# A change to a kernel

A Trainium2 kernel in raw Bass. Each change is traced through the code before it is run; then its result is given, and at the end why.

## The inputs

From the reference program:

~~~python
D_MODEL = 1024
BATCH = 1
SEQ = 256
DEPTH = 2
DEC_BATCH = 8
DEC_SEQ = 4
PAST_LEN = 2048
PAGE_SIZE = 128
D_MIX = 2 * D_MODEL
D_POOL = D_MIX // 4
POOL_WINDOWS = (2, 4, 8, 16)
POOL_GROUPS = len(POOL_WINDOWS)
POOL_GROUP = D_POOL // POOL_GROUPS
POOL_BUF = max(POOL_WINDOWS) - 1
D_SSM = D_MIX - D_POOL
HEAD_DIM = 64
N_HEADS = D_SSM // HEAD_DIM
N_GROUPS = 4
HEADS_PER_GROUP = N_HEADS // N_GROUPS
D_STATE = 128
CONV_W = 4
CHUNK = 128
D_XBC = D_SSM + 2 * N_GROUPS * D_STATE
D_IN_PROJ = D_POOL + D_SSM + D_XBC + N_HEADS
D_FF = 2816
N_EXPERTS = 8
TOP_K = 2
D_FF_EXPERT = 2816
N_DENSE = (DEPTH + 1) // 2
N_MOE = DEPTH // 2
ALPHA = (2.0 * DEPTH) ** 0.25
BETA = (8.0 * DEPTH) ** -0.25
LN_EPS = 1e-5
RMS_EPS = 1e-6
kernel_name = "pool_ssd_hybrid_decode_step"
~~~

The reference program's inputs, by name, type and shape:

~~~text
x_prompt: float32 [1, 256, 1024]
x_sample: float32 [8, 4, 1024]
state_pool: float32 [2, 8, 15, 512]
state_conv: float32 [2, 8, 3, 2560]
state_ssm: float32 [2, 8, 24, 64, 128]
w_in: float32 [2, 1024, 4632]
conv_w: float32 [2, 4, 2560]
conv_b: float32 [2, 2560]
dt_bias: float32 [2, 24]
A_log: float32 [2, 24]
D_skip: float32 [2, 24]
ssm_norm_w: float32 [2, 1536]
pool_w: float32 [2, 4, 128, 128]
pool_scale: float32 [2, 512]
w_out: float32 [2, 2048, 1024]
ln1_g: float32 [2, 1024]
ln1_b: float32 [2, 1024]
ln2_g: float32 [2, 1024]
ln2_b: float32 [2, 1024]
ffn_w_gate: float32 [1, 1024, 2816]
ffn_w_up: float32 [1, 1024, 2816]
ffn_w_down: float32 [1, 2816, 1024]
router_w: float32 [1, 1024, 8]
router_b: float32 [1, 8]
moe_w_gate: float32 [1, 8, 1024, 2816]
moe_w_up: float32 [1, 8, 1024, 2816]
moe_w_down: float32 [1, 8, 2816, 1024]
~~~

## The kernel

This version passes the check below. Parts that the changes do not touch are left out, as marked.

~~~python
from contextlib import ExitStack
import numpy as np
import concourse.bass as bass
from concourse import mybir
F32 = mybir.dt.float32
F32R = mybir.dt.float32r
I32 = mybir.dt.int32
ALU = mybir.AluOpType
ACT = mybir.ActivationFunctionType
AX = mybir.AxisListType
P = 128
D = 1024
SEQ = 256
NB, DL = 8, 4
NS = NB * DL
T = SEQ + NS
KD = D // P
D_POOL, D_SSM, N_STATE, N_GRP, NH, HD = 512, 1536, 128, 4, 24, 64
D_XBC = D_SSM + 2 * N_GRP * N_STATE
D_IN = D_POOL + D_SSM + D_XBC + NH
# ... lines 21 to 34 left out
HG = NH // N_GRP
# ... lines 36 to 86 left out
def shape_constants():
# ... lines 88 to 91 left out
    same = (i[:, None] // DL == i[None, :] // DL) & (i[:, None] < NS) & (i[None, :] < NS)
# ... lines 93 to 102 left out
    c[:NS, C_VAL + 2] = 1.0
# ... lines 104 to 115 left out
class Count:
    def __init__(self, sem):
        self.sem, self.n, self.it, self.per = sem, 0, 0, 0
    def value(self):
        return self.n + self.per * self.it if self.per else self.n
    def loop(self, it, per, times):
        return _Loop(self, it, per, times)
# ... lines 123 to 136 left out
class Order:
    def __init__(self, engine, sem):
        self.engine, self.own, self.last = engine, Count(sem), None
    def did(self, ins, event=None):
        c = event or self.own
        ins.then_inc(c.sem, 1)
        c.n += 1
        self.last = c
        return ins
    def sync(self):
        self.engine.wait_ge(self.last.sem, self.last.value())
def trunk(nc, x_prompt, x_sample, state_pool, state_conv, state_ssm, w_in, conv_w, conv_b, dt_bias, A_log, D_skip,
# ... lines 149 to 151 left out
    with ExitStack() as ctx:
# ... lines 153 to 160 left out
        def sem(name):
            if name not in sems:
                sems[name] = ctx.enter_context(nc.semaphore(name))
            return sems[name]
# ... lines 165 to 185 left out
        bias_h = [m.take(f"bias_h{l}", [P, NH]) for l in range(DEPTH)]
        alog = [m.take(f"alog{l}", [P, NH]) for l in range(DEPTH)]
        dsk = [m.take(f"dsk{l}", [P, ST]) for l in range(DEPTH)]
        dskb = [m.take(f"dskb{l}", [P, NH]) for l in range(DEPTH)]
        wdt = [m.take(f"wdt{l}", [P, KD, NH]) for l in range(DEPTH)]
# ... lines 191 to 193 left out
        dts = {n: m.take("dt_" + n, [P, 3, NH]) for n in
               ("v", "a", "e", "s", "s2", "p", "dt", "dtA", "cum", "tot", "ew", "etot")}
        expA = m.take("expA", [P, NH])
# ... lines 197 to 199 left out
        selc = m.take("selc", [P, NH], F32R)
# ... lines 201 to 220 left out
        ecp = m.take("ecp", [P, ST, P + NS])
# ... lines 222 to 229 left out
        xdt = m.take("xdt", [P, D_SSM])
# ... lines 231 to 233 left out
        yst = [m3.take(f"yst{i}", [NS, GT * P]) for i in range(2)]
# ... lines 235 to 238 left out
        wx = m.take("wx", [P, D_SSM])
# ... lines 240 to 246 left out
        calone = m.take("calone", [P, NB * (NS + DL)])
# ... lines 248 to 322 left out
        def zero(out, n, m_=P):
            nc.tensor.matmul(out, zer[:, 0:m_], zer[:, 0:1].to_broadcast([P, n]), start=True, stop=False, skip_group_check=True)
# ... lines 325 to 340 left out
        def _(sp):
# ... lines 342 to 344 left out
            sp.dma_start(xin[0:NS, 2, :], x_sample.rearrange("b t d -> (b t) d")).then_inc(q, 16)
            def small_parameters():
# ... lines 347 to 352 left out
                for l in range(DEPTH):
# ... lines 354 to 360 left out
                    first(bias_h[l][:, :], dt_bias[l:l + 1, :].to_broadcast([P, NH]))
                    first(alog[l][:, :], A_log[l:l + 1, :].to_broadcast([P, NH]))
                    first(dskb[l][:, :], D_skip[l:l + 1, :].to_broadcast([P, NH]))
                    first(wdt[l][:, :, :], wv[l][:, :, D_IN - NH:D_IN])
                first(rw[:, :, :], router_w[0].rearrange("(k p) e -> p k e", p=P))
                first(rb[:, :], router_b[0:1, :].to_broadcast([P, NE]))
# ... lines 367 to 374 left out
                    load(Unit(b + j), 256, wv[l][:, :, XCOL + 256 * j:XCOL + 256 * j + 256])
                if l == 0:
                    small_parameters()
                with sp.Fori(0, 2) as i:
                    for j in range(3):
                        load(Unit(b + 3 + j, i, 3), 256, wv[l][:, :, bass.ds(XCOL + 256 * (3 + j) + 768 * i, 256)])
                load(Unit(b + 9), 256, wv[l][:, :, XCOL + 2304:XCOL + 2560])
                for j in range(2):
                    load(Unit(b + 10 + j), 256, wv[l][:, :, 256 * j:256 * j + 256])
                with sp.Fori(0, 2) as i:
                    for j in range(3):
                        load(Unit(b + 12 + j, i, 3), 256, wv[l][:, :, bass.ds(D_POOL + 256 * j + 768 * i, 256)])
                b += U_WIN
                for j in range(U_WOUT):
                    if j == RING:
                        sp.wait_ge(sem("tail_stored"), 64 * (l + 1))
                        for t in range(ST):
                            if t >= 3:
                                sp.wait_ge(sem(f"state_out{t % 3}"), 16 * (4 * l + t // 3))
                            sp.dma_start(h0[t % 3][:, :, :],
                                         state_ssm[l].rearrange("b h p n -> (h p) b n")[P * t:P * t + P])\
                                .then_inc(sem(f"state_in{t % 3}"), 16)
                    load(Unit(b + j), D, ov[l][:, 2 * j:2 * j + 2, :])
                b += U_WOUT
                if l == 0:
                    with sp.Fori(0, 3) as i:
                        for j in range(6):
                            load(Unit(b + j, i, 6), 256,
                                 (gv, uv)[j % 2][:, :, bass.ds(768 * i + 256 * (j // 2), 256)])
                    for j in range(18, U_GU):
                        load(Unit(b + j), 256, (gv, uv)[j % 2][:, :, 256 * (j // 2):256 * (j // 2) + 256])
                    b += U_GU
                    with sp.Fori(0, 3) as i:
                        for j in range(3):
                            load(Unit(b + j, i, 3), D, dv[:, bass.ds(2 * j + 6 * i, 2), :])
                    for j in range(9, U_DN):
                        load(Unit(b + j), D, dv[:, 2 * j:2 * j + 2, :])
            def expert(j, u, e):
                kind, c, h = EXPERT[j]
                f0, w = FCH[c]
                if isinstance(e, int):
                    e = slice(e, e + 1)
                else:
                    e = bass.ds(e, 1)
                if kind == "d":
                    src = (edv[e, :, f0 // P:f0 // P + 4, 512 * h:512 * h + 512] if h < 2 else
                           edv[e, :, f0 // P:f0 // P + 2, :])
                    load(u, 512 if h < 2 else D, src.rearrange("e p k c -> p (e k) c"))
                else:
                    v = egv if kind == "g" else euv
                    src = v[e, :, 4 * h:4 * h + 4, f0:f0 + w] if h < 2 else v[e, :, :, f0:f0 + w]
                    load(u, w, src.rearrange("e p k c -> p (e k) c"))
            with sp.Fori(0, NE) as e:
                for j in range(U_EXP):
                    expert(j, Unit(U_MOE + j, e, U_EXP), e)
            for j in range(AHEAD):
                expert(j, Unit(U_MOE + NE * U_EXP + j), 0)
            sp.wait_ge(sem("count_ready"), 1)
            over = sp.value_load(cnti[0:1, 0:1], min_val=0, max_val=T)
            with sp.If(over > P):
                for r in range(2):
                    b = U_MOE + NE * U_EXP * (1 + r)
                    with sp.Fori(0, NE - 1) as e:
                        for j in range(AHEAD, U_EXP + AHEAD):
                            expert(j % U_EXP, Unit(b + j, e, U_EXP), e + j // U_EXP)
                    for j in range(AHEAD, U_EXP + AHEAD):
                        expert(j % U_EXP, Unit(b + (NE - 1) * U_EXP + j), (NE - 1 + j // U_EXP) % NE)
            for a in range(3):
                sp.wait_ge(sem("out_ready"), a + 1)
                if a < 2:
                    sp.dma_start(y_prompt[0, P * a:P * a + P, :], acc[:, a, :]).then_inc(sem("y_stored"), 16)
                else:
                    sp.dma_start(y_sample.rearrange("b t d -> (b t) d"), acc[0:NS, 2, :])\
                      .then_inc(sem("y_stored"), 16)
            sp.wait_ge(sem("y_stored"), 48)
        def tile_out(l, n):
            return TILE_BANKS + 2 * U_WIN * l + n
        @block.gpsimd
        def _(pool):
            ev = Order(pool, sem("pool_did"))
# ... lines 455 to 461 stand in the diff
            blkm = Count(sem("bblk_ready"))
            for l in range(DEPTH):
                if l:
                    pool.wait_ge(sem("mix_ready"), 5 * l)
                else:
                    for t in (calone[:, :], cumT[:, :], cumTh[:, :].bitcast(F32), cumTl[:, :].bitcast(F32)):
                        ev.did(nc.gpsimd.memset(t, 0.0))
                    ev.did(nc.gpsimd.memset(zer[:, :].bitcast(F32), 0.0), mem)
                pool.dma_start(histc[:, :], state_conv[l].rearrange("b k c -> (b k) c")).then_inc(sem("hist_in"), 16)
                pool.dma_start(histp[:, :], state_pool[l].rearrange("b k c -> (b k) c")).then_inc(sem("hist_in"), 16)
                if l:
                    pool.wait_ge(sem("plo_done"), N_GRP)
                    pool.dma_start(plw[:, :, :], pool_w[l].rearrange("g c d -> c g d")).then_inc(sem("plw_in"), 16)
                else:
                    pool.wait_ge(sem("params_ready"), 1)
                if l:
                    pool.wait_ge(sem("x_ready"), 16 + KD)
                ev.did(nc.gpsimd.memset(xpad[:, :, 0:HIST], 0.0), mem)
                ev.did(nc.gpsimd.memset(upad[:, :, 0:PB], 0.0), mem)
                pool.wait_ge(sem("tile_out"), tile_out(l, XT))
                ev.did(nc.gpsimd.tensor_copy(
                    ctail[:, :, 0:HIST], xpad[:, :, SEQ:SEQ + HIST]), tails)
                for b in range(NB):
                    o = CS0 + CSEG * b + DL
                    ev.did(nc.gpsimd.tensor_copy(ctail[:, :, HIST * (b + 1):HIST * (b + 2)],
                                                 xpad[:, :, o:o + HIST]), tails)
                pool.wait_ge(used, L_BASE[l] + U_WIN + RING)
                pool.wait_ge(sem("tile_out"), tile_out(l, XT + N_GRP))
                ev.did(nc.gpsimd.tensor_copy(utail[:, :, 0:PB], upad[:, :, SEQ:SEQ + PB]), tails)
                for b in range(NB):
                    o = PS0 + PSEG * b + DL
                    ev.did(nc.gpsimd.tensor_copy(utail[:, :, PB * (b + 1):PB * (b + 2)],
                                                 upad[:, :, o:o + PB]), tails)
                pool.wait_ge(sem("tail_out"), 7 * (l + 1))
                pool.dma_start(conv_p[l, 0], tailc[0:HIST, :]).then_inc(sem("tail_stored"), 16)
                pool.dma_start(conv_s[l].rearrange("b k c -> (b k) c"), tailc[HIST:HIST * (NB + 1), :])\
                    .then_inc(sem("tail_stored"), 16)
                pool.dma_start(pool_p[l, 0], tailp_p[:, :]).then_inc(sem("tail_stored"), 16)
                pool.dma_start(pool_s[l].rearrange("b k c -> (b k) c"), tailp_s[:, :]).then_inc(sem("tail_stored"), 16)
                pool.wait_ge(sem("tail_stored"), 64 * (l + 1))
                for b in range(3):
                    n = P if b < 2 else NS
                    q = 3 * l + b
# ... lines 505 to 521 stand in the diff
                            cbT[0:n, g:g + 1, 0:n].to_broadcast([n, HG, n]), ALU.mult), decm)
                def blocked(g):
                    if g:
                        pool.wait_ge(sem("update_mm"), ST * l + GT * g)
                    else:
                        pool.wait_ge(sem("ydiag_mm"), 12 * (l + 1))
                        ev.did(nc.gpsimd.memset(bblk[:, :, :], 0.0))
                        ev.sync()
                    ev.did(nc.gpsimd.tensor_tensor(
                        bblk[0:NS, :, :], btok[0:NS, g:g + 1, :].to_broadcast([NS, NB, P]),
                        cst[0:NS, C_BM:C_BM + NB].unsqueeze(2).to_broadcast([NS, NB, P]), ALU.mult), blkm)
                def alone(g):
                    if g:
                        pool.wait_ge(sem("yoff_mm"), ST * l + GT * g)
                    elif l:
                        pool.wait_ge(sem("yoff_mm"), ST * l)
                    ev.did(nc.gpsimd.tensor_copy(calone[:, :].rearrange("p (b x) -> p b x", b=NB)[:, :, 0:DL],
                                                 by_sample(xact[:, ST + N_GRP + g, SEQ:T])), alm)
                def summed(g):
                    pool.wait_ge(sem("sq_done"), 5 * l + g + 1)
                    for t in (1, 2):
                        if t == 2:
                            ev.sync()
                        ev.did(nc.gpsimd.tensor_tensor(sq[:, GT * g, 0:SEQ], sq[:, GT * g, 0:SEQ],
                                                       sq[:, GT * g + t, 0:SEQ], ALU.add), sqm if t == 2 else None)
                for g in range(N_GRP):
                    blocked(g)
                    alone(g)
                    if g:
                        summed(g - 1)
                    else:
                        pool.wait_ge(sem("hout_ready"), 3 * (l + 1))
                        pool.dma_start(ssm_p[l, 0].rearrange("h p n -> (h p) n").rearrange("(t q) n -> q t n", q=P),
                                       hout[:, :, :]).then_inc(sem("hout_stored"), 16)
                summed(N_GRP - 1)
                for j in range(3):
                    pool.wait_ge(sem(f"state_out{j}"), 16 * (ST // 3) * (l + 1))
                pool.wait_ge(sem("hout_stored"), 16 * (l + 1))
            pool.wait_ge(sem("x_ready"), 32)
            pool.dma_start(gbc[:, :], ln2_g[1:2, :].to_broadcast([P, D])).then_inc(sem("ln_bc"), 16)
            pool.dma_start(bbc[:, :], ln2_b[1:2, :].to_broadcast([P, D])).then_inc(sem("ln_bc"), 16)
        @block.scalar
        def _(act):
            A = nc.scalar
            ev = Order(act, sem("act_did"))
            C = {}
            def did(ins, name=None):
                if name is None:
                    return ev.did(ins)
                if name not in C:
                    C[name] = Count(sem(name))
                return ev.did(ins, C[name])
            A.sem_inc(sem("tile_out"), TILE_BANKS)
            C["tile_out"] = Count(sem("tile_out"))
            C["tile_out"].n = TILE_BANKS
            act.wait_ge(sem("x_loaded"), 48)
            did(A.copy(selc[:, :], cst[:, C_ID:C_ID + NH]))
            for k in range(KD):
                act.wait_ge(sem("xt_turned"), k + 1)
                did(A.copy(xT[:, k, :], bank[k][:, 0:T]))
                did(A.copy(xh[:, k, :], bank[k][:, 0:T]), "x_done")
            for j in range(AHEAD):
                split_hi(act, Unit(j))
            act.wait_ge(sem("in_loaded"), 16 * NL)
            for l in range(DEPTH):
                act.wait_ge(sem("par_turned"), l + 1)
                did(A.copy(par_a[l][:, :], bank[6 + l][:, 0:R_A]))
                did(A.copy(par_b[l][:, :], bank[6 + l][:, R_A:R_A + R_B]), "params_done")
                for h in range(2):
                    w = slice(HD * h, HD * h + HD)
                    did(A.copy(dsk[l][w, :], dskb[l][w, h:NH:2]))
            did(A.activation(expA[:, :], alog[0][:, :], ACT.Exp), "params_ready")
            for l in range(DEPTH):
                b = L_BASE[l]
                act.wait_ge(sem("padded"), 1 + 2 * (l + 1))
                act.wait_ge(sem("hist_turned"), 2 * l + 1)
                did(A.copy(xpad[:, :, CS0:CS0 + NB * CSEG].rearrange("p c (b k) -> p c b k", k=CSEG)[:, :, :, 0:HIST],
                           bank[6][:, 0:XT * NB * HIST].rearrange("p (c b k) -> p c b k", b=NB, k=HIST)), "hist_done")
                act.wait_ge(sem("hist_turned"), 2 * l + 2)
                did(A.copy(upad[:, :, PS0:PS0 + NB * PSEG].rearrange("p g (b k) -> p g b k", k=PSEG)[:, :, :, 0:PB],
# ... lines 602 to 640 left out
                for j in range(6):
                    split_hi(act, Unit(b + 12 + j + AHEAD))
                    if j == 0:
                        act.wait_ge(sem("dt_a"), l + 1)
                        did(A.activation(dts["e"][:, :, :], dts["a"][:, :, :], ACT.Exp, scale=-1.0), "dt_e")
# ... lines 646 to 652 left out
                    if j == 2:
                        act.wait_ge(sem("cum_mm"), l + 1)
                        did(A.copy(cumT[0:NH, :], bank[6][0:NH, 0:T]))
                        did(A.copy(cumTh[0:NH, :], bank[6][0:NH, 0:T]), "cumh")
# ... lines 657 to 666 left out
                did(A.activation(dts["ew"][:, :, :], dts["ew"][:, :, :], ACT.Exp))
                did(A.activation(dts["etot"][:, :, :], dts["tot"][:, :, :], ACT.Exp), "ew_ready")
                for bl in range(3):
                    n = P if bl < 2 else NS
                    q = 3 * l + bl
                    act.wait_ge(sem("b_turned"), q + 1)
                    if bl:
                        act.wait_ge(sem("state_mm"), 8 * l + 4 * bl)
                    did(A.copy(btok[0:n, :, :], bank[7][0:n, :].rearrange("p (g c) -> p g c", g=N_GRP)), "btok_ready")
                    for g in range(N_GRP + 1):
# ... lines 677 to 679 left out
                        if g:
                            act.wait_ge(sem("ydiag_mm"), 4 * q + g)
                            did(A.copy(y[:, GT * (g - 1):GT * g, P * bl:P * bl + n],
                                       bank[5][:, 0:GT * n].rearrange("p (t c) -> p t c", t=GT)), "y_diag")
                            if bl == 0:
                                act.wait_ge(sem("ecp_mm"), 4 * l + g)
                                did(A.activation(ecp[:, GT * (g - 1):GT * g, :],
                                                 bank[7][:, 0:GT * (P + NS)].rearrange("p (t c) -> p t c", t=GT),
                                                 ACT.Exp), "ecp_done")
                    if bl == 0:
                        act.wait_ge(sem("tail_stored"), 64 * (l + 1))
                        for g in range(N_GRP):
                            act.wait_ge(sem("state_mm"), 8 * l + g + 1)
# ... lines 693 to 697 left out
                def by_token(g):
# ... lines 699 to 701 left out
                    did(A.copy(yst[g % 2][:, :], bank[6][0:NS, 0:GT * P]), "yst_ready")
# ... lines 703 to 755 left out
                if l == 0:
# ... lines 757 to 763 left out
                    with act.Fori(0, 3) as i:
                        with ev.own.loop(i, 3, 3), C.setdefault("silu_done", Count(sem("silu_done"))).loop(i, 3, 3), \
                                C.setdefault("hh_done", Count(sem("hh_done"))).loop(i, 3, 3):
# ... lines 767 to 783 left out
            for h in range(2):
                for a in range(3):
                    n = P if a < 2 else NS
# ... lines 787 to 829 left out
            def items(base):
                names = dict(xgh_done=2, back_done=2, hTh_done=6, gate_done=6, yh_done=2)
                with act.Fori(0, NE) as e:
                    with ExitStack() as loops:
                        for name, per in names.items():
                            loops.enter_context(C.setdefault(name, Count(sem(name))).loop(e, per, NE))
# ... lines 836 to 844 left out
            for a in range(3):
                n = P if a < 2 else NS
# ... lines 847 to 849 left out
        def _(dve):
# ... lines 851 to 853 left out
            def did(ins, name=None):
                if name is None:
                    return ev.did(ins)
                if name not in C:
                    C[name] = Count(sem(name))
                return ev.did(ins, C[name])
            def loop(it, times, **names):
                stack = ExitStack()
                for name, per in names.items():
                    stack.enter_context(C.setdefault(name, Count(sem(name))).loop(it, per, times))
                return stack
            V.sem_inc(split_done, RING)
            for name, n in (("hf_done", 1), ("hl_done", 1), ("acc_added", 1)):
                V.sem_inc(sem(name), n)
                C[name] = Count(sem(name))
# ... lines 869 to 874 left out
            for l in range(DEPTH):
# ... lines 876 to 900 left out
                D3 = {k: t[:, :, :] for k, t in dts.items()}
                dve.wait_ge(sem("dt_mm"), l + 1)
                did(V.tensor_tensor(D3["v"], bank[7][:, 0:72].rearrange("p (b h) -> p b h", b=3),
                                    bias_h[l][:, :].unsqueeze(1).to_broadcast([P, 3, NH]), ALU.add))
# ... lines 905 to 915 left out
                did(V.tensor_tensor(D3["s2"], D3["s"], D3["s"], ALU.mult))
                ev.sync()
                did(V.tensor_scalar(D3["p"], D3["s2"], 1.0 / 17, None, ALU.mult))
                for k in (15, 13, 11, 9, 7, 5, 3):
                    ev.sync()
                    did(V.scalar_tensor_tensor(D3["p"], D3["p"], 1.0 / k, D3["s2"], ALU.add, ALU.mult))
                ev.sync()
                did(V.scalar_tensor_tensor(D3["p"], D3["p"], 1.0, D3["s"], ALU.add, ALU.mult))
                did(V.tensor_scalar(D3["a"], D3["v"], 0.0, None, ALU.max))
                ev.sync()
                did(V.scalar_tensor_tensor(D3["dt"], D3["p"], 2.0, D3["a"], ALU.mult, ALU.add))
                ev.sync()
                did(V.scalar_tensor_tensor(D3["dtA"], D3["dt"], -1.0,
                                           expA[:, :].unsqueeze(1).to_broadcast([P, 3, NH]), ALU.mult, ALU.mult),
                    "dtA_ready")
                def pooling(g, w):
                    s_ = (win_a, win_b)[g % 2]
                    did(V.tensor_scalar(pdiff[:, g, 0:SEQ], s_[:, g, PB:PB + SEQ], 1.0 / w, None, ALU.mult))
                    did(V.tensor_scalar(by_sample(pdiff[:, g, SEQ:T]),
                                        s_[:, g, PS0:].rearrange("p (b k) -> p b k", k=PSEG)[:, :, PB:],
                                        1.0 / w, None, ALU.mult))
                    ev.sync()
                    did(V.tensor_tensor(pdiff[:, g, 0:16], s_[:, g, PB:PB + 16],
                                        cst[:, C_INVC + 16 * g:C_INVC + 16 * g + 16], ALU.mult))
                    ev.sync()
                    did(V.tensor_tensor(pdiff[:, g, 0:SEQ], pdiff[:, g, 0:SEQ], upad[:, g, PB:PB + SEQ],
                                        ALU.subtract))
                    did(V.tensor_tensor(by_sample(pdiff[:, g, SEQ:T]), by_sample(pdiff[:, g, SEQ:T]),
                                        upad[:, g, PS0:].rearrange("p (b k) -> p b k", k=PSEG)[:, :, PB:],
                                        ALU.subtract), "pdiff_done")
                for j in range(6):
                    split_lo(dve, Unit(b + 12 + j + AHEAD))
                    if j == 0:
                        dve.wait_ge(sem("tile_out"), tile_out(l, XT + N_GRP))
                        src, L = upad, PLINE
                        for step, w in enumerate(WINDOWS):
                            out = (win_a, win_b)[step % 2]
                            lo_ = w - 1
                            half = w // 2
                            did(V.tensor_tensor(out[:, step:N_GRP, lo_:L], src[:, step:N_GRP, lo_:L],
                                                src[:, step:N_GRP, lo_ - half:L - half], ALU.add))
                            ev.sync()
                            src = out
                    for g in ((0,), (1,), (2, 3), (), (), ())[j]:
                        pooling(g, WINDOWS[g])
                    if j == 3:
                        dve.wait_ge(sem("cum_mm"), l + 1)
                        did(V.tensor_copy(D3["cum"], bank[7][:, 128:200].rearrange("p (b h) -> p b h", b=3)))
                        did(V.tensor_copy(D3["tot"], bank[7][:, 256:328].rearrange("p (b h) -> p b h", b=3)))
                        ev.sync()
                        did(V.tensor_tensor(D3["ew"], D3["tot"], D3["cum"], ALU.subtract), "ew_arg")
                        dve.wait_ge(sem("cumh"), l + 1)
                        did(V.tensor_tensor(cumTl[0:NH, :], cumT[0:NH, :], cumTh[0:NH, :].bitcast(F32), ALU.subtract),
                            "cuml")
                for bl in range(3):
                    n = P if bl < 2 else NS
                    q = 3 * l + bl
                    def exponents(g):
                        k = 4 * q + g
                        dve.wait_ge(sem("bc_mm"), k + 1)
                        if g >= 2 or bl:
                            dve.wait_ge(sem("ydiag_mm"), k - 1)
                        for x in range(HG):
                            h = HG * g + x
                            src = bank[2 * (g % 2) + x // 4][0:n, n * (x % 4):n * (x % 4) + n]
                            did(V.tensor_scalar(dec[g % 2][0:n, x, 0:n], src, dts["cum"][0:n, bl, h:h + 1], 0.0,
                                                ALU.subtract, ALU.min), "seg_ready" if x == HG - 1 else None)
                    for j in range(3):
                        if bl and j == 0:
                            dve.wait_ge(sem("wx_ready"), q)
                            dve.wait_ge(sem("ydiag_mm"), 4 * q)
                        dve.wait_ge(sem("x_turned"), 3 * q + j + 1)
                        did(V.tensor_tensor(xdt[0:n, 512 * j:512 * j + 512].rearrange("p (h d) -> p h d", d=HD),
                                            bank[4 + j][0:n, :].rearrange("p (h d) -> p h d", d=HD),
                                            dts["dt"][0:n, bl, 8 * j:8 * j + 8].unsqueeze(2)
                                            .to_broadcast([n, 8, HD]), ALU.mult), "xdt_ready")
                    exponents(0)
                    dve.wait_ge(sem("cb_mm"), q + 1)
                    if bl:
                        dve.wait_ge(sem("decay_masked"), 4 * q)
# ... lines 996 to 1002 stand in the diff
                            dve.wait_ge(sem("yoff1_mm"), N_GRP * l + g + 1)
                            dve.wait_ge(sem("y_diag"), 4 * q + g + 1)
                            yy = y[:, GT * g:GT * g + GT, P:2 * P]
                            yt = ytmp[:, :].rearrange("p (t c) -> p t c", t=GT)
                            did(V.tensor_tensor(yt, bank[(6, 4)[g % 2]][:, 0:GT * P].rearrange("p (t c) -> p t c", t=GT),
                                                ecp[:, GT * g:GT * g + GT, 0:P], ALU.mult), "yoff1_done")
                            ev.sync()
                            did(V.tensor_tensor(yy, yy, yt, ALU.add))
                            ev.sync()
                        hv = hT[:, :].rearrange("p (h d) -> p h d", d=HD)
                        did(V.tensor_tensor(hv, hv, dts["etot"][:, 1, :].unsqueeze(2).to_broadcast([P, NH, HD]),
                                            ALU.mult))
                        ev.sync()
                        for g in range(N_GRP):
                            dve.wait_ge(sem("state_mm"), 8 * l + 4 + g + 1)
                            hg = hT[:, 384 * g:384 * g + 384]
                            did(V.tensor_tensor(hg, hg, bank[g][:, 0:384], ALU.add), "h2_done")
                dve.wait_ge(sem("y_diag"), 12 * (l + 1))
                for t in range(ST):
                    dve.wait_ge(sem("h0_turned"), ST * l + t + 1)
                    dve.wait_ge(sem("update_mm"), ST * l + t + 1)
                    for i in range(NB):
                        hv = h0[t % 3][:, i, :]
                        last_token = P + DL * i + DL - 1
                        did(V.scalar_tensor_tensor(hv, hv, ecp[:, t, last_token:last_token + 1],
                                                   bank[4 + i // 4][:, P * (i % 4):P * (i % 4) + P],
                                                   ALU.mult, ALU.add), "state_new" if i == NB - 1 else None)
                    did(V.scalar_tensor_tensor(y[:, t, 0:SEQ], xact[:, t, 0:SEQ], dsk[l][:, t:t + 1], y[:, t, 0:SEQ],
                                               ALU.mult, ALU.add))
                    ev.sync()
                    did(V.tensor_tensor(y[:, t, 0:SEQ], y[:, t, 0:SEQ], zs[:, t, 0:SEQ], ALU.mult),
                        "gated" if t % GT == GT - 1 else None)
                yt = ytmp[:, :].rearrange("p (t c) -> p t c", t=ST)
                ys = y[:, :, SEQ:T]
                did(V.tensor_tensor(yt, xact[:, 0:ST, SEQ:T], dsk[l][:, :].unsqueeze(2).to_broadcast([P, ST, NS]),
                                    ALU.mult))
                ev.sync()
                did(V.tensor_tensor(ys, ys, yt, ALU.add))
                dve.wait_ge(sem("yst_turned"), N_GRP * (l + 1))
                ev.sync()
                did(V.tensor_tensor(yt, bank[7][:, 0:ST * NS].rearrange("p (t c) -> p t c", t=ST),
                                    ecp[:, :, P:P + NS], ALU.mult))
                ev.sync()
                did(V.tensor_tensor(ys, ys, yt, ALU.add))
                ev.sync()
                did(V.tensor_tensor(ys, ys, zs[:, :, SEQ:T], ALU.mult), "gated")
                dve.wait_ge(sem("sq_done"), 5 * (l + 1))
                sg3 = sq[:, :, SEQ:T].rearrange("p (g t) c -> p g t c", t=GT)
                for t in (1, 2):
                    did(V.tensor_tensor(sg3[:, :, 0, :], sg3[:, :, 0, :], sg3[:, :, t, :], ALU.add),
                        "sq_summed_s" if t == 2 else None)
                    ev.sync()
                split_lo(dve, Unit(b + U_WIN + AHEAD))
                for g in range(N_GRP):
                    dve.wait_ge(sem("rms_mm"), N_GRP * l + g + 1)
                    did(V.tensor_scalar(rms[:, g, :], bank[g][:, 0:T], 1.0 / (GT * P), RMS_EPS, ALU.mult, ALU.add),
                        "rms_in")
                def lower(g):
                    dve.wait_ge(sem("mixh_done"), 5 * l + g + 1)
                    if g == 0:
                        did(V.tensor_tensor(mixl[:, 0:N_GRP, :], plo[:, :, :], mixh[:, 0:N_GRP, :].bitcast(F32),
                                            ALU.subtract), "mix_ready")
                    else:
                        a0 = N_GRP + GT * (g - 1)
                        did(V.tensor_tensor(mixl[:, a0:a0 + GT, :], y[:, GT * (g - 1):GT * g, :],
                                            mixh[:, a0:a0 + GT, :].bitcast(F32), ALU.subtract), "mix_ready")
                lower(0)
                for g in range(N_GRP):
                    dve.wait_ge(sem("rms_sqrt"), N_GRP * l + g + 1)
                    did(V.reciprocal(rms[:, g, :], rms[:, g, :]))
                    ev.sync()
                    for t in range(GT * g, GT * g + GT):
                        did(V.scalar_tensor_tensor(y[:, t, :], y[:, t, :], pa[:, R_NW + t:R_NW + t + 1],
                                                   rms[:, g, :], ALU.mult, ALU.mult),
                            "normed" if t == GT * g + GT - 1 else None)
                    if g:
                        lower(g)
                lower(N_GRP)
                b += U_WIN
                for j in range(1, U_WOUT):
                    split_lo(dve, Unit(b + j + AHEAD))
                b += U_WOUT
                def norm(v, end_unit):
# ... lines 1086 to 1094 left out
                    for h in range(2):
                        half = res[:, 4 * h:4 * h + 4, :]
                        did(V.scalar_tensor_tensor(half, bank[0][:, 0:T].unsqueeze(1).to_broadcast([P, 4, T]),
# ... lines 1098 to 1153 left out
            def wide(name):
                return r3[name][:, 0:3].unsqueeze(2).to_broadcast([P, 3, NE])
            for j in range(3):
                dve.wait_ge(sem(f"state_out{j}"), 16 * (ST // 3) * DEPTH)
            for h in range(2):
                for a in range(3):
                    n = P if a < 2 else NS
# ... lines 1161 to 1167 left out
            did(V.tensor_tensor(R["lg"], bank[6][:, 0:3 * NE].rearrange("p (a e) -> p a e", a=3),
                                rb[:, :].unsqueeze(1).to_broadcast([P, 3, NE]), ALU.add))
            rev = cst[:, C_REV:C_REV + NE].unsqueeze(1).to_broadcast([P, 3, NE])
# ... lines 1171 to 1199 left out
            did(V.tensor_tensor(R["M"], R["M"], cst[:, C_VAL:C_VAL + 3].unsqueeze(2).to_broadcast([P, 3, NE]),
# ... lines 1201 to 1226 left out
            def scattered(s, r, o):
                a, h = r // 2, r % 2
                n = P if a < 2 else NS
# ... lines 1230 to 1284 left out
            for a in range(3):
                n = P if a < 2 else NS
# ... lines 1287 to 1303 left out
        def _(pe):
# ... lines 1305 to 1311 left out
            for k in range(KD):
                for a in range(3):
                    n = P if a < 2 else NS
                    last = turn(bank[k][:, P * a:P * a + n], xin[0:n, a, P * k:P * k + P], n)
                last.then_inc(sem("xt_turned"), 1)
            for l in range(DEPTH):
# ... lines 1318 to 1354 left out
                for a in range(3):
                    n = P if a < 2 else NS
                    for k in range(KD):
                        last = add(bank[7][0:n, NH * a:NH * a + NH], xT[:, k, P * a:P * a + n], wdt[l][:, k, :],
# ... lines 1359 to 1365 left out
                dA = dts["dtA"]
                for a in range(3):
                    mm(bank[7][:, 128 + NH * a:128 + NH * a + NH], tri if a < 2 else tri2, dA[:, a, :])
                    mm(bank[7][:, 256 + NH * a:256 + NH * a + NH], ones if a < 2 else blk2, dA[:, a, :])
                    n = P if a < 2 else NS
                    last = mm(bank[6][0:NH, P * a:P * a + n], dA[:, a, :], (tri if a < 2 else tri2)[:, 0:n])
# ... lines 1372 to 1401 left out
                for bl in range(3):
                    n = P if bl < 2 else NS
                    q = 3 * l + bl
                    w = slice(P * bl, P * bl + n)
                    if bl:
                        pe.wait_ge(sem("y_diag"), 4 * q)
                        pe.wait_ge(sem("ecp_done"), N_GRP * (l + 1))
                    if bl == 2:
# ... lines 1410 to 1413 left out
                            last.then_inc(sem("x_turned"), 1)
# ... lines 1415 to 1417 left out
                    if bl == 1:
                        pe.wait_ge(sem("h1_done"), 4 * (l + 1))
                    if bl == 2:
                        pe.wait_ge(sem("h2_done"), 4 * (l + 1))
                    def sums(g):
                        if g >= 2:
                            pe.wait_ge(sem("seg_ready"), 4 * q + g - 1)
                        for x in range(HG):
                            o = bank[2 * (g % 2) + x // 4][:, n * (x % 4):n * (x % 4) + n]
                            s_ = selc[:, HG * g + x:HG * g + x + 1].to_broadcast([P, P])
# ... lines 1428 to 1430 left out
                    def inside(g):
# ... lines 1432 to 1434 left out
                        for x in range(HG):
                            h = HG * g + x
                            last = mm(bank[5][HD * (x % 2):HD * (x % 2) + HD, n * (x // 2):n * (x // 2) + n],
                                      xdt[0:n, HD * h:HD * h + HD], dec[g % 2][0:n, x, 0:n])
                        last.then_inc(sem("ydiag_mm"), 1)
                    def decays(g):
                        if g:
                            pe.wait_ge(sem("ecp_done"), N_GRP * l + g)
                        for t in range(GT * g, GT * g + GT):
                            for h in range(2):
                                last = mm(bank[7][HD * h:HD * h + HD, (P + NS) * (t % GT):(P + NS) * (t % GT + 1)],
                                          cst[:, C_ID + 2 * t + h:C_ID + 2 * t + h + 1].to_broadcast([P, HD]),
# ... lines 1447 to 1449 left out
                    pe.wait_ge(sem("xdt_ready"), 3 * q + 1)
# ... lines 1451 to 1454 left out
                    pe.wait_ge(sem("xdt_ready"), 3 * (q + 1))
                    pe.wait_ge(sem("btok_ready"), q + 1)
                    for g in range(N_GRP):
# ... lines 1458 to 1460 left out
                        if bl == 0:
                            decays(g)
                    if bl == 1:
# ... lines 1464 to 1470 left out
                    if bl < 2:
                        pe.wait_ge(sem("wx_ready"), q + 1)
                        pe.wait_ge(sem("seg_ready"), 4 * q + 4)
                        for g in range(N_GRP):
                            mm(bank[g][:, 0:384], btok[:, g, :], wx[:, 384 * g:384 * g + 384])\
                                .then_inc(sem("state_mm"), 1)
# ... lines 1477 to 1482 left out
                pe.wait_ge(sem("wx_ready"), 3 * (l + 1))
# ... lines 1484 to 1490 left out
                def outputs_turned(g):
                    pe.wait_ge(sem("yst_ready"), N_GRP * l + g + 1)
                    for t in range(GT * g, GT * g + GT):
                        last = turn(bank[7][:, NS * t:NS * t + NS], yst[g % 2][:, P * (t % GT):P * (t % GT) + P], NS)
# ... lines 1495 to 1498 left out
                for t in range(ST):
# ... lines 1500 to 1502 left out
                    for h in range(2):
                        last = mm(bank[4 + h][:, :], wx[:, P * t:P * t + P], bblk[:, 4 * h:4 * h + 4, :])
# ... lines 1505 to 1511 left out
                    for i in range(NB):
                        last = mm(bank[6][0:NS, P * (t % GT):P * (t % GT) + P], calone[:, NS * i:NS * i + NS],
# ... lines 1514 to 1575 left out
            for k in range(KD):
                pe.wait_ge(sem("x_done"), 3 * KD + k + 1)
                for a in range(3):
                    n = P if a < 2 else NS
# ... lines 1580 to 1582 left out
                for a in range(3):
                    n = P if a < 2 else NS
# ... lines 1585 to 1599 left out
            def gather(it, quarter):
                pe.wait_ge(sem("pick_ready"), 3 * it + 3)
                for k in (2 * quarter, 2 * quarter + 1):
                    for a in range(3):
                        n = P if a < 2 else NS
# ... lines 1605 to 1615 left out
            def clear_outputs():
                for h in range(2):
                    for w in range(2):
                        mm(bank[5 + h][:, 256 * w:256 * w + 256], zer[:, 0:P], zer[:, 0:1].to_broadcast([P, 256]))
            def item(it, s, b, e, per):
# ... lines 1621 to 1631 left out
                for j in range(U_EXP):
# ... lines 1633 to 1667 left out
                    if j == J_BACK:
                        pe.wait_ge(sem("acc_added"), 6 * s + 7)
                        for a in range(3):
                            n = P if a < 2 else NS
# ... lines 1672 to 1702 left out
_OUTS = [(1, SEQ, D), (NB, DL, D), (DEPTH, 1, PB, D_POOL), (DEPTH, 1, HIST, D_XBC), (DEPTH, 1, NH, HD, N_STATE),
         (DEPTH, NB, PB, D_POOL), (DEPTH, NB, HIST, D_XBC), (DEPTH, NB, NH, HD, N_STATE)]
# ... lines 1705 to 1718 left out
~~~

## The check

Each version is built for the chip and then run in the instruction-level simulator with its race detector on. The run must end, and the outputs must be finite and agree with the reference within bounds. A version can fail by a data race, a semaphore race, a deadlock, NaN or inf, wrong values, a read of memory that it has not written, or a refusal by the build. The simulator fills memory that was never written with NaN and refuses most reads of bytes that still belong to an earlier tile. The race detector takes semaphore waits and drains, with what follows from them, as order. Queue order serves between TensorE's matmuls and transposes, except in the row-tile case below; on another engine it does not order a compute instruction's write after an earlier compute instruction's read, whatever the distance. It also counts as data races, when nothing orders them, two engines on one PSUM bank and 32-partition quadrant, reads included; two matmuls from different row tiles of one tiling mode into one bank and quadrant; and two Pool instructions in which different Q7 cores both read or both write the same 16 partitions, the cores being counted from each operand's start partition. A wait on an engine's compute instruction covers its earlier compute instructions. Most reads of SBUF or PSUM bytes last written under another tensor's name are refused, padding included.

## Change 1, to the kernel above

~~~diff
--- before.py
+++ after.py
@@ -455,7 +455,6 @@
             mem = Count(sem("padded"))
             tails = Count(sem("tails_packed"))
             decm = Count(sem("decay_masked"))
-            wxm = Count(sem("wx_ready"))
             alm = Count(sem("calone_ready"))
             sqm = Count(sem("sq_summed"))
             wxz = Count(sem("wx_padded"))
@@ -505,17 +504,10 @@
                     pool.wait_ge(sem("cb_ready"), q + 1)
                     for g in range(N_GRP):
                         k = 4 * q + g
-                        if g == 2:
-                            pool.wait_ge(sem("ew_ready"), l + 1)
-                            pool.wait_ge(sem("xdt_ready"), 3 * (q + 1))
-                            if b:
-                                pool.wait_ge(sem("state_mm"), 8 * l + 4 * b)
-                            if b == 2:
-                                for r in (NS, 2 * NS):
-                                    ev.did(nc.gpsimd.memset(wx[r:2 * r, :], 0.0), wxz)
-                            ev.did(nc.gpsimd.tensor_tensor(
-                                wx[0:n, :].rearrange("p (h d) -> p h d", d=HD), xdt[0:n, :].rearrange("p (h d) -> p h d", d=HD),
-                                dts["ew"][0:n, b, :].unsqueeze(2).to_broadcast([n, NH, HD]), ALU.mult), wxm)
+                        if b == 2 and g == 2:
+                            pool.wait_ge(sem("state_mm"), 8 * (l + 1))
+                            for r in (NS, 2 * NS):
+                                ev.did(nc.gpsimd.memset(wx[r:2 * r, :], 0.0), wxz)
                         pool.wait_ge(sem("decay_exp"), k + 1)
                         ev.did(nc.gpsimd.tensor_tensor(
                             dec[g % 2][0:n, :, 0:n], dec[g % 2][0:n, :, 0:n],
@@ -996,7 +988,14 @@
                     did(V.tensor_tensor(cbT[0:n, :, 0:n], bank[4][0:n, 0:4 * n].rearrange("p (g c) -> p g c", g=4),
                                         (tri if bl < 2 else tri2)[0:n, 0:n].unsqueeze(1).to_broadcast([n, 4, n]),
                                         ALU.mult), "cb_ready")
-                    for g in range(1, N_GRP):
+                    exponents(1)
+                    dve.wait_ge(sem("ew_ready"), l + 1)
+                    if bl:
+                        dve.wait_ge(sem("state_mm"), 8 * l + 4 * bl)
+                    did(V.tensor_tensor(
+                        wx[0:n, :].rearrange("p (h d) -> p h d", d=HD), xdt[0:n, :].rearrange("p (h d) -> p h d", d=HD),
+                        dts["ew"][0:n, bl, :].unsqueeze(2).to_broadcast([n, NH, HD]), ALU.mult), "wx_ready")
+                    for g in range(2, N_GRP):
                         exponents(g)
                     if bl == 1:
                         for g in range(N_GRP):
~~~

### Trace

1. The diff, hunk by hunk.
 - Pool declarations: `wxm = Count(sem("wx_ready"))` goes. Semaphore `wx_ready`.
 - Pool block loop: the `wx` product goes, with its waits on `ew_ready`, `xdt_ready` and `state_mm`. The two memsets of `wx` rows 32:64 and 64:128 stay, for `b == 2 and g == 2`, behind `state_mm >= 8 * (l + 1)`.
 - Vector block loop: `exponents(1)` is pulled out, then waits on `ew_ready` and `state_mm`, then the product into `wx` with an increment of `wx_ready`, then `exponents(2)` and `exponents(3)`. Buffers `wx`, `xdt`, `dts["ew"]`; no PSUM operand.

2. Names and counts. The Pool code has no other use of `wxm`. On Vector, `did(..., "wx_ready")` makes a fresh `Count` at its first use. There is one increment per block, so after block q the value is q+1: 1, 2, 3 in layer 0 and 4, 5, 6 in layer 1. The printed waiters want `q + 1` (PE, bl < 2), `3 * (l + 1)` (PE), and `q` (Vector, bl > 0). All agree. Only one engine now increments, so no mixture of increments can meet a wait.

3. Operand legality. The output `wx[0:n]` and inputs `xdt[0:n]` and `dts["ew"][0:n, bl, :]` are SBUF and start at partition 0. The shapes are [n, 24, 64], the last one broadcast. Two SBUF inputs that start in one quadrant are outside the hang that the Trainium skill gives for VectorE. The dtypes are those that Pool used.

4. Is the Vector write of `wx` ordered after PE's reads? At bl = 1 it waits `state_mm >= 8l + 4`, which is the end of the four matmuls reading `wx` in block 0. At bl = 2 the threshold is 8l + 8, after block 1's. At bl = 0 in layer 1 there is no `state_mm` wait. The last readers are layer 0's `mm(bank[4 + h][:, :], wx[:, P * t:P * t + P], ...)`, and Vector itself passed `update_mm >= ST * l + t + 1` up to t = 11, so those are complete. Closed.

5. Pool memsets against Vector's writes. In block 2 Vector writes rows 0:32 and Pool rows 32:128, which are disjoint. Block 1's Vector write covers rows 0:128. PE waited `wx_ready >= q + 1` before the state matmuls, and Pool waits `state_mm >= 8 * (l + 1)`, so both that write and the reads precede the memsets. Across layers, PE's update matmuls have to follow the memsets, as step 6 finds, and Vector has waited on `update_mm`. Closed.

6. Does PE still see the zero rows? Formerly `wx_ready` came after the memsets on Pool's queue, so `pe.wait_ge(sem("wx_ready"), 3 * (l + 1))` covered them. Now it does not. The lines right after it are left out, a possible `wx_padded` wait among them. The update matmul also reads `bblk`, whose producer is `blocked(g)` on Pool, issued after the whole b loop and incrementing `bblk_ready`. Any wait that makes that operand valid is a wait on a later Pool instruction, and such a wait covers the earlier memsets. The risk is closed through `bblk`.

7. Is the read of `dts["ew"]` valid? ACT exponentiates `ew`, then does `etot` with `ew_ready`; that increment covers the earlier instruction. Vector waits `ew_ready >= l + 1`. The next layer's Vector overwrite of `ew` comes after its `update_mm` waits, and PE had waited `wx_ready >= 3 * (l + 1)` before those matmuls, so the block-2 product is complete. ACT's in-place exponential follows that overwrite through `ew_arg`.

8. Overwriting `xdt` after the product read it. At bl = 1 and 2 `dve.wait_ge(sem("wx_ready"), q)` now waits on Vector's own previous product, which is the order needed for a write after a read. The `ydiag_mm >= 4 * q` beside it orders PE's reads. For bl = 0 in layer 1 the chain of step 7 serves.

9. Reading `xdt` after Vector wrote it. The three `xdt` writes (j = 0, 1, 2) precede the product on the same queue, with no `ev.sync()`. The Trainium skill warns that VectorE's DRAIN does not make a same-engine read-after-write safe. Which wait orders it? In layer 0, bl = 0, Vector's waits in between are `bc_mm >= 1`, `cb_mm >= 1`, `bc_mm >= 2`, `ew_ready >= 1`. `ew_ready` predates the block. `cb_mm` follows at least PE's wait `xdt_ready >= 3q + 1`, enough for j = 0 only if nothing more stands between.

10. That leaves `bc_mm >= 4q + 2`, from `sums(1)`. The call to `sums(1)` is in a left-out line. The printed frame is: `xdt_ready >= 3q + 1`, four hidden lines, `xdt_ready >= 3 * (q + 1)`, `btok_ready`, `for g in range(N_GRP):`, three hidden lines, `if bl == 0: decays(g)`. The three lines have to hold `inside(g)` and a guarded later `sums`. If that is `sums(g + 1)` from g = 0 on, `sums(1)` is issued after PE passed `xdt_ready >= 3 * (q + 1)`, and Vector's `bc_mm` wait in `exponents(1)` covers all three `xdt` writes. If both `sums(0)` and `sums(1)` stand before the loop, j = 1 and 2 have no covering wait at bl = 0. The frame leaves one hidden line after the end of `decays` and four for the `cb_mm` matmul group, which fits a single `sums(0)` up front. The product's place after `exponents(1)`, not before it, also fits. The order is probable but not printed.

11. Deadlock. The product needs `ew_ready`, issued by ACT before its block loop from Vector work already done. At bl = 1, `state_mm >= 8l + 4` needs PE's `wx_ready >= q + 1` and `seg_ready >= 4q + 4` for block 0, both issued by Vector in block 0. At bl = 2, `state_mm >= 8l + 8` needs block 1's product and exponents plus the `yoff1` exchange; Vector waits for all of that state in block 1's `h2_done` loop already. `exponents(2)` waits `ydiag_mm >= 4q + 1`, whose chain runs over ACT's exponential and Pool's mask for g = 0, which do not use `wx`. No cycle.

12. Waits removed from Pool. The mask waits `cb_ready` and `decay_exp`, unchanged. `blocked(0)` reads `btok` after `ydiag_mm >= 12 * (l + 1)`, and PE had waited `btok_ready` before those matmuls. Vector's overwrite of `cbT` waits `decay_masked >= 4 * q` and does not lean on the old Pool meaning of `wx_ready`. PE's use of the masks has to follow `decay_masked`, not `wx_ready`. Nothing printed loses an order.

13. Weighing. Counts, values, `wx` reuse and the cycle check close on printed lines, and the zero rows close through `bblk`. The riskiest new access is Vector's read of `xdt[0:n]` just written by Vector, closed by `exponents(1)`'s wait on `bc_mm >= 4q + 2` if `sums(1)` follows PE's `xdt_ready >= 3 * (q + 1)`, which the line frame favours. The forecast is a pass, with a data race on `xdt` as the remaining risk.

Verdict before the run: it passes the check (chance of passing: 80 in 100).

### Result

The version failed with a data race.

~~~text
RaceCondition: Single-core race (core 0)
READ(xdt_117) without proper synchronization with prior op WRITE(xdt_117) which is DVE instruction #157, but this READ is only synchronized with DVE instructions through #156.
Prior Instruction I-4853 : DVE TensorTensor wait:S[x_turned]>=2 out=[dt.float32@xdt_117_set+512:[[1536, 128], [1, 512]]] in=[dt.float32@bank5_set:[[512, 128], [1, 512]], dt.float32@dt_dt_87_set+8:[[72, 128], [1, 8], [0, 64]]] op=AluOpType.mult  update:S[xdt_ready]++1
Current Instruction I-4873 : DVE TensorTensor wait:S[ew_ready]>=1 out=[dt.float32@wx_122_set:[[1536, 128], [1, 1536]]] in=[dt.float32@xdt_117_set:[[1536, 128], [1, 1536]], dt.float32@dt_ew_91_set:[[72, 128], [1, 24], [0, 64]]] op=AluOpType.mult  update:S[wx_ready]++1
~~~

## Trying a fix

Steps 9 and 10 found this fault. The unordered write is DVE #157, I-4853, the j = 1 product at xdt+512; the reader I-4873 is ordered only through #156. A repair has to wait for all three xdt products, so xdt_ready must reach 3 * (q + 1).

~~~diff
--- before.py
+++ after.py
@@ -991,4 +991,5 @@
                     exponents(1)
                     dve.wait_ge(sem("ew_ready"), l + 1)
+                    dve.wait_ge(sem("xdt_ready"), 3 * (q + 1))
                     if bl:
                         dve.wait_ge(sem("state_mm"), 8 * l + 4 * bl)
~~~

Each block increments xdt_ready three times, all issued earlier on Vector, so 3 * (q + 1) is reached without another engine's help and covers j = 0, 1 and 2. The wait cannot deadlock and changes no count. The remaining risk is a second race hidden by the first, chiefly PE's update matmuls against the zeroed wx rows in left-out lines; the bblk chain makes that unlikely. Chance of passing: 88 in 100.

The patched version passed the check.

The run confirms that waiting for all three `xdt` products removes the race and that no second fault shows in the simulator; the patched version was not run on a chip. It does not show where PE issues `sums(1)`; the failing run's message does show that Vector's wait on `bc_mm` did not cover the j = 1 write, so `sums(1)` is not held behind PE's wait on `xdt_ready` for `3 * (q + 1)`. The patch cures the fault and keeps the product on Vector. It gives up only the freedom to start that product before the `xdt` writes complete. The reason given for the patch is too strict in saying that `xdt_ready` must reach that count: an `ev.sync()` just before the product, which waits on the last instruction of `exponents(1)`, would cover the three writes as well.

## Why change 1 failed

Queue order does not make a same-engine read-after-write safe; the check's message and the Trainium skill's VectorE page both bear this out. Before the change, Pool's explicit wait on `xdt_ready` for `3 * (q + 1)` protected the read.

On a chip (not run) harm is unlikely: the page reports that one intervening Vector operation removes the stale read, and 13 stand after the j = 2 write (six, one, six). It still calls for a semaphore in general.

The trace in hindsight. Step 9 asked the right question and found that only j = 0 had a printed covering wait. Step 10 then closed it with an assumption: "fits a single `sums(0)` up front". A count of lines cannot establish that order, and the message refutes it as protection.

The printed code already gave the warning. `if g >= 2:` guards the wait inside `sums`, since `sums(0)` and `sums(1)` use separate banks, and no printed line of `sums` names `xdt`; both could therefore be issued before the loop. Elsewhere Vector places `ev.sync()` between a write and its dependent read. Step 13 should have ranked the data race first rather than call the order favoured. The placement after `exponents(1)` was also no evidence of safety.

Step 12's close, "Nothing printed loses an order", is false as well: the diff takes away the wait that had ordered the product's read of `xdt`, and puts no such wait on Vector. Steps 6 and 8 hold, and the patched version keeps their arrangements.

To carry over. When a product moves onto the engine that writes its input, keep a completion wait that covers every piece of that input, or an explicit drain; a wait on the last piece, or on a later compute instruction of the same engine, covers them all. A wait on another engine counts only if its chain of waits visibly leads back to such a wait.
